# A change to a kernel

A Trainium2 kernel in Tile. Each change is traced through the code before it is run; then its result is given, and at the end why.

## The inputs

From the reference program:

~~~python
D_MODEL = 1024
BATCH = 1
SEQ = 256
DEPTH = 2
N_EVEN = (DEPTH + 1) // 2
N_ODD = DEPTH // 2
EPS = 1e-6
ROPE_THETA = 10000.0
Q_BLOCK = 128
GDN_HEADS = 4
GDN_DK = 128
GDN_DV = 128
GDN_CONV = 4
GDN_CHUNK = 64
GDN_QK = GDN_HEADS * GDN_DK
GDN_V = GDN_HEADS * GDN_DV
GDN_CONV_CH = 2 * GDN_QK + GDN_V
MOBA_HEADS = 4
MOBA_DH = 128
MOBA_BLOCK = 256
MOBA_TOPK = 3
MOBA_W = MOBA_HEADS * MOBA_DH
HY_SIZES = (GDN_CONV_CH, GDN_V, GDN_HEADS, GDN_HEADS, MOBA_W, MOBA_W, MOBA_W)
HY_IN = sum(HY_SIZES)
HY_SPLITS = tuple(int(i) for i in np.cumsum(HY_SIZES)[:-1])
HY_OUT = GDN_V + MOBA_W
MLA_HEADS = 8
MLA_Q_RANK = 512
MLA_KV_RANK = 256
MLA_NOPE = 128
MLA_ROPE = 64
MLA_V = 128
MLA_IN = MLA_Q_RANK + MLA_KV_RANK + MLA_ROPE
PEER_HEADS = 8
PEER_NKEYS = 128
PEER_EXPERTS = PEER_NKEYS * PEER_NKEYS
PEER_DKEY = 256
PEER_TOPK = 16
PEER_TOK_CHUNK = 128
GRID_W = 64
HEAD_DIM = 64
ATT_Q_HEADS = 8
ATT_KV_HEADS = 2
ATT_Q_W = ATT_Q_HEADS * HEAD_DIM
HY_WIDTH = 512
HY_ORDER = 2
def setup_inputs(seed=0):
    out = dict(first_inputs(seed))
    for name, value in second_inputs(seed + 1).items():
        if name != "x":
            out[name + "_2"] = value
    return out
def setup_inputs(seed=0):
    import zlib
    import numpy as np
    out = dict(_drawn_inputs(seed))
    spreads = {}
    factors = {'norm_mix': 4.912,
     'norm_ffn': 3.372,
     'gdn_o_norm': 6.533,
     'mla_q_norm': 8.0,
     'mla_kv_norm': 8.0,
     'ln_mix_2': 3.016,
     'attn_qnorm_2': 8.0,
     'attn_knorm_2': 8.0,
     'hy_b1_2': 5.589,
     'hy_b2_2': 4.136,
     'hy_b3_2': 3.303,
     'hy_freq_2': 8.0,
     'gla_b_lr_2': 2.879,
     'gla_onorm_2': 6.891,
     'ln_x_2': 8.0,
     'ln_mem_2': 8.0,
     'x_qnorm_2': 8.0,
     'x_knorm_2': 8.0,
     'ln_mlp_2': 3.728}
    for name, (base, spread) in spreads.items():
        noise = np.random.default_rng([zlib.crc32(name.encode()), seed]).standard_normal(out[name].shape)
        drawn = base * np.exp(spread * noise) if base else spread * noise
        out[name] = jnp.asarray(drawn.astype(out[name].dtype))
    for name, factor in factors.items():
        out[name] = (out[name] * factor).astype(out[name].dtype)
    return out
~~~

## The kernel

This version passes the check below. Parts that the changes do not touch are left out, as marked.

~~~python
import math
from contextlib import ExitStack
import numpy as np
import concourse.bacc as bacc
import concourse.bass as bass
import concourse.tile as tile
from concourse import mybir
F = mybir.dt.float32
H = mybir.dt.float16
R = mybir.dt.float32r
I32 = mybir.dt.int32
U32 = mybir.dt.uint32
AF = mybir.ActivationFunctionType
OP = mybir.AluOpType
AX = mybir.AxisListType
PSUM = bass.MemoryType.PSUM
P = 128
T = 256
D = 1024
# ... lines 20 to 33 left out
def pair(w, per):
    b = o2(w)
    n, _, m = b.shape
# ... lines 37 to 52 left out
def constants():
# ... lines 54 to 80 left out
    inv64 = (f32(10000.0) ** (-np.arange(0, 64, 2, dtype=f32) / f32(64))).astype(f32)
    c.add("inv128", inv128[i % 64].reshape(P, 1))
    c.add("inv64", inv64[i % 32].reshape(P, 1))
# ... lines 84 to 94 left out
    tt = np.arange(T)[:, None]
# ... lines 96 to 214 left out
def drain(g):
    for _ in g:
        pass
def together(*threads):
    live = list(threads)
    while live:
        for g in list(live):
            try:
                next(g)
            except StopIteration:
                live.remove(g)
        yield
def piped(units, depth=3):
    it = iter(units)
    live = []
    more = True
    while True:
        for g in list(live):
            try:
                next(g)
            except StopIteration:
                live.remove(g)
        if more and len(live) < depth:
            g = next(it, False)
            if g is False:
                more = False
            elif g is not None:
                try:
                    next(g)
                    live.append(g)
                except StopIteration:
                    pass
        if not live and not more:
            return
        yield
def late(n, g):
    for _ in range(n):
        yield
    yield from g
# ... lines 254 to 263 left out
def spaced(g, rate):
    return paced((1 for _ in g), rate)
def some(n, g):
    for _ in range(n):
        next(g, None)
        yield
def seq(*gs):
    for g in gs:
        yield from g
STAGES = ["mix0", "peer0", "mix1", "peer1", "fin", "mixb0", "cross0", "mlp0", "mixb1", "cross1", "mlp1"]
class Norm:
# ... lines 275 to 289 left out
    def step(self, k):
        p = self.p
        if k == 0 and self.shift is not None:
            for x in range(2):
# ... lines 294 to 297 left out
                else:
                    p.tt(col, sh, p.hx[0][:, :, T:T + 2].bitcast(F), OP.subtract)
        if self.mul is not None:
# ... lines 301 to 303 left out
            p.stt(hl, self.src[:, k, :], m, hh.bitcast(F), OP.mult, OP.subtract)
# ... lines 305 to 313 left out
        for i in range(self.sums):
            for t in range(2):
                p.mm(self.ps[:, 2 * i + t:2 * i + t + 1], self.sum[i][:, t * P:(t + 1) * P], p.c("ones")[:, 0:1],
                     True, True, True)
        self.columns()
    def wide(self):
        p = self.p
        pb = p.ps.tile([P, 2, P], F, name="ps_rs", tag="aux")
        for t in range(2):
            p.spread(pb[:, t, :], self.r[:, t:t + 1])
        return pb.rearrange("p a b -> p (a b)")
    def spread(self):
        self.rs = self.pool.tile([P, T], F, name="n_rs")
        self.p.act(self.rs, self.wide(), AF.Copy)
    def after(self):
        yield
    def tail(self):
        self.finish()
        yield
        self.spread()
        yield
class FinalNorm(Norm):
    def __init__(self, p, w, mul, h):
        super().__init__(p, p.xT, KT, mul, h)
        self.w = w
        self.sums = 2
    def columns(self):
        p = self.p
        v = self.pool.tile([P, 4], F, name="fn_v")
        p.ts(v, self.ps, 0.5 / D, OP.mult)
        p.ts(v[:, 0:2], v[:, 0:2], 0.5 * EPS, OP.add)
        p.stt(v[:, 2:4], v[:, 0:2], EPS, v[:, 2:4], OP.mult, OP.add)
        r = p.newton(self.pool, v, 4)
        self.r, self.r1 = r[:, 2:4], r[:, 0:2]
    def after(self):
        p = self.p
        r, self.r = self.r, self.r1
        rs = self.wide()
        self.r = r
        for k in range(KT):
            p.stt(p.xT[:, k, :], p.xT[:, k, :], self.w[:, k:k + 1], rs, OP.mult, OP.mult)
            yield
class Program:
    def __init__(self, tc, ap, vat, cat, order, stages):
        self.tc, self.nc, self.ap, self.vat, self.cat = tc, tc.nc, ap, vat, cat
        self.order = order
        self.stages = stages
        self.seen = []
        self.raw, self.split = {}, {}
        self.n_dma = self.n_split = 0
    def _dma(self, i):
        name, j, kind = self.order[i]
        t = self.wraw.tile([P, D], F, name="wraw")
        self.nc.sync.dma_start(t, self.ap[name][j])
        self.raw[i] = t
    def _split(self, i):
        if self.order[i][2] == "raw":
            return
        raw = self.raw.pop(i)
        h = self.wsp.tile([P, D], R, name="wh")
        l = self.wsp.tile([P, D], R, name="wl")
        self.nc.scalar.activation(h, raw, AF.Copy)
        self.nc.vector.tensor_tensor(l, raw, h.bitcast(F), op=OP.subtract)
        self.split[i] = (h, l)
    def block(self, name, j, kind="split"):
        key = (name, j, kind)
        i = len(self.seen)
        self.seen.append(key)
        if self.order is None:
            if kind == "raw":
                return self.wraw.tile([P, D], F, name="wraw")
            return self.wsp.tile([P, D], R, name="wh"), self.wsp.tile([P, D], R, name="wl")
        assert self.order[i] == key, (self.order[i], key)
        last = len(self.order)
        while self.n_split < min(i + self.ahead_split + 1, last):
            while self.n_dma <= self.n_split:
                self._dma(self.n_dma)
                self.n_dma += 1
            self._split(self.n_split)
            self.n_split += 1
            while self.n_dma < min(self.n_split + self.ahead_dma, last):
                self._dma(self.n_dma)
                self.n_dma += 1
        if kind == "raw":
            return self.raw.pop(i)
        return self.split.pop(i)
    def v(self, name, j=0, n=1):
        a, _ = self.vat[name]
# ... lines 402 to 404 left out
        return self.cst[:, a:b]
    def mm(self, out, lhsT, rhs, start=True, stop=True, skip=False):
        self.nc.tensor.matmul(out, lhsT, rhs, start=start, stop=stop, skip_group_check=skip)
    def mm3(self, out, w, x, start, stop, skip=False):
        (wh, wl), (xh, xl) = w, x
        self.mm(out, wh, xh, start, False, skip)
        self.mm(out, wh, xl, False, False, skip)
        self.mm(out, wl, xh, False, stop, skip)
    def act(self, out, in_, func, scale=1.0, bias=0.0, **k):
        self.nc.scalar.activation(out, in_, func, bias=bias, scale=scale, **k)
    def tt(self, out, a, b, op):
        self.nc.vector.tensor_tensor(out, a, b, op=op)
    def ts(self, out, a, s1, op0, s2=None, op1=None):
        if op1 is None:
            self.nc.vector.tensor_scalar(out, a, s1, None, op0=op0)
        else:
            self.nc.vector.tensor_scalar(out, a, s1, s2, op0=op0, op1=op1)
    def stt(self, out, a, s, b, op0, op1):
        self.nc.vector.scalar_tensor_tensor(out, a, s, b, op0=op0, op1=op1)
    def transpose(self, out, in_):
        n = in_.shape[0]
        self.nc.tensor.transpose(out, in_, self.c("id")[:n, :n])
    def gemm_o2(self, out, w, x, kts=KT, k0=0, start=True, stop=True):
        wh, wl = w
        xh, xl = x
        for k in range(kts):
            self.mm3(out, (wh[:, k * P:(k + 1) * P], wl[:, k * P:(k + 1) * P]), (xh[:, k0 + k, :], xl[:, k0 + k, :]),
                     start and k == 0, stop and k == kts - 1)
    def gemm_o1(self, outs, w, x, per, k0, start, stop):
        wh, wl = w
        xh, xl = x
        for k in range(per):
            for t in range(2):
                ts = slice(t * P, (t + 1) * P)
                xx = (xh[:, k0 + k, ts], xl[:, k0 + k, ts])
                ww = (wh[:, k * 512:(k + 1) * 512], wl[:, k * 512:(k + 1) * 512])
                s, e = start and k == 0, stop and k == per - 1
                self.mm(outs[t], xx[0], ww[0], s, False)
                self.mm(outs[t], xx[0], ww[1], False, False)
                self.mm(outs[t], xx[1], ww[0], False, e)
    def newton(self, pool, u, n):
# ... lines 446 to 456 stand in the diff
        u = pool.tile([P, n], F, name="is_v", bufs=2)
        self.ts(u, ps, scale * f, OP.mult, EPS * f, OP.add)
        return self.newton(pool, u, n)
    def spread(self, out, r):
        self.mm(out, r.to_broadcast([P, P]), self.c("id"))
    def norm_units(self, nrm, hh, hl, mul, add):
        pool = nrm.pool
        rs = nrm.wide()
        for k in range(nrm.nt):
            t = pool.tile([P, T], F, name="nsq", bufs=2)
            self.tt(t, rs, nrm.src[:, k, :], OP.mult)
            self.ts(t, t, mul[:, k:k + 1], OP.mult, add[:, k:k + 1], OP.add)
            self.act(hh[:, k, :], t, AF.Copy)
            self.tt(hl[:, k, :], t, hh[:, k, :].bitcast(F), OP.subtract)
    def split_to(self, h, l, src):
        self.act(h, src, AF.Copy)
        self.tt(l, src, h.bitcast(F), OP.subtract)
    def sin_of(self, pool, out, ang, cosine, rows=P):
# ... lines 475 to 477 left out
        self.ts(k, ang, 1.0 / (2.0 * math.pi), OP.mult, 0.25 if cosine else 0.0, OP.add)
        self.ts(k, k, MAGIC, OP.add, MAGIC, OP.subtract)
        self.stt(r, k, -TWO_PI_HI, ang, OP.mult, OP.add)
        self.stt(r, k, -TWO_PI_MID, r, OP.mult, OP.add)
        self.stt(r, k, -TWO_PI_LO, r, OP.mult, OP.add)
        if cosine:
            self.ts(r, r, math.pi / 2, OP.add)
        self.ts(r, r, 3.1415925, OP.min, -3.1415925, OP.max)
        self.act(out, r, AF.Sin)
    def run(self):
        tc, nc = self.tc, self.nc
        with ExitStack() as ctx:
            self.wraw = ctx.enter_context(tc.tile_pool(name="wraw", bufs=4, reuse_waits="tile"))
            self.wsp = ctx.enter_context(tc.tile_pool(name="wsp", bufs=4, reuse_waits="tile"))
            self.ahead_split, self.ahead_dma = 2, 3
            self.per = ctx.enter_context(tc.tile_pool(name="per", bufs=1, reuse_waits="tile"))
            self.ps = ctx.enter_context(tc.tile_pool(name="ps", bufs=2, space=PSUM, reuse_waits="tile"))
# ... lines 495 to 504 left out
            if any(x in self.stages for x in ("mix0", "peer0", "mix1")):
                self.cond = self.condctx.enter_context(tc.tile_pool(name="condp", bufs=1, side="right")).tile([P, D], F, name="cond")
# ... lines 507 to 551 left out
    def silu(self, out, c):
        self.act(out, c, AF.Tanh, scale=0.5)
        self.stt(out, out, 1.0, c, OP.add, OP.mult)
        self.ts(out, out, 0.5, OP.mult)
    def load_cond(self):
        c = self.ap["c"]
        raw = self.wraw.tile([P, D], F, name="wraw")
        self.nc.sync.dma_start(raw, bass.AP(tensor=c.tensor, offset=c.offset, ap=[[0, P], [1, D]]))
        self.silu(self.cond, raw)
    def mod_part(self, l, lo, hi):
        for j in range(lo, hi):
            w = self.block(f"mod{l}", j, "raw")
# ... lines 564 to 568 left out
    def mods_done(self, l, hi):
        n = {16: ("nmix", 0, 8), 40: ("nffn", 1, 32)}.get(hi)
        if n:
            self.stt(self.ab[l][:, n[1], :], self.modT[l][:, n[2]:n[2] + 8], 1.0, self.v(f"{n[0]}{l}", 0, 8), OP.add, OP.mult)
# ... lines 573 to 575 left out
    def residual(self, out_ps, n, g=None):
        if g is None:
            self.tt(self.xT[:, n, :], out_ps, self.xT[:, n, :], OP.add)
        else:
            self.stt(self.xT[:, n, :], out_ps, g, self.xT[:, n, :], OP.mult, OP.add)
# ... lines 581 to 588 left out
    def attention_unit(self, pool, pool_ps, score, vs, q, causal, scale, put, tag="at"):
# ... lines 590 to 602 left out
        self.ts(m[:, 1:2], m[:, 0:1], -scale, OP.mult)
# ... lines 604 to 607 left out
        self.ts(p, p, m[:, 3:4], OP.mult)
# ... lines 609 to 616 left out
    def rope_tables(self, pool, name, c, s):
        ap = self.ap["pos"]
        pi = pool.tile([P, T], I32, name="pos_i")
        self.nc.sync.dma_start(pi, bass.AP(tensor=ap.tensor, offset=ap.offset, ap=[[0, P], [1, T]]))
        pf = pool.tile([P, T], F, name="pos_f")
        self.nc.vector.tensor_copy(pf, pi)
        self.ts(pf, pf, self.c(name), OP.mult)
        self.sin_of(pool, c, pf, True)
        self.sin_of(pool, s, pf, False)
# ... lines 626 to 633 left out
    def mix(self, l, nrm):
# ... lines 635 to 637 left out
        with ExitStack() as ctx:
            pool = ctx.enter_context(tc.tile_pool(name="hyb", bufs=1, reuse_waits="tile"))
            rc = pool.tile([P, T], F, name="rope_c")
            rs = pool.tile([P, T], F, name="rope_s")
# ... lines 642 to 655 left out
            early = ectx.enter_context(tc.tile_pool(name="early", bufs=1, reuse_waits="tile"))
            eps_ = ectx.enter_context(tc.tile_pool(name="earlyps", bufs=1, space=PSUM, reuse_waits="tile"))
            pn_ = eps_.tile([P, 16], F, name="ps_n")
            pn = [pn_[:, 0:8], pn_[:, 8:16]]
            spool = ectx.enter_context(tc.tile_pool(name="spectra", bufs=1, side="right", reuse_waits="tile"))
            spectrum = self.spectra(0, spool, eps_, "sf") if "mixb0" in self.stages else iter(())
            self.load_cond()
            next(spectrum, None)
            for i, _ in enumerate(self.mod_part(0, 0, 16)):
                if i % 2:
                    nrm.step(i // 2)
                if i in (3, 5, 7, 9, 11, 13):
                    next(spectrum, None)
            nrm.finish()
            self.modulated(nrm, 0, 0)
            self.rope_tables(early, "inv128", rc, rs)
            def unit_ba():
                pool = early
# ... lines 674 to 686 left out
                self.ts(beta, beta, 0.5, OP.mult, 0.5, OP.add)
                self.ts(hbeta, beta, 0.5, OP.mult)
# ... lines 689 to 693 left out
                for t in range(2):
                    self.stt(g[:, t, :], sp[:, t, :], -1.0, ea, OP.mult, OP.mult)
            def unit_conv(i):
                pool = early
# ... lines 698 to 705 left out
                self.ts(y, xp[:, 0:T], self.v("conv", i), OP.mult)
                for j in range(1, 4):
                    self.stt(y, xp[:, j:j + T], self.v("conv", j * 12 + i), y, OP.mult, OP.add)
# ... lines 709 to 711 left out
                self.stt(s, th, 1.0, y, OP.add, OP.mult)
# ... lines 713 to 731 left out
            def unit_z(i):
# ... lines 733 to 738 left out
                self.stt(zz, zz, 1.0, ps, OP.add, OP.mult)
            def unit_qk(i):
# ... lines 741 to 746 left out
                yield from self.rope(pool, (qb, kb)[i // 4][:, i % 4, :], x, rc, rs, "rot128")
            def unit_v():
                outs = [self.ps.tile([P, 512], F, name="ps_v", tag="mm") for _ in range(2)]
# ... lines 750 to 766 left out
            drain(together(piped(units_a()), spectrum))
            ectx.close()
            def rest():
                yield from piped(units_b())
                yield from unit_v()
                yield from piped(units_m(), 4)
                yield from half(1)
# ... lines 774 to 786 left out
            def mods():
                yield from self.mod_part(0, 16, 24)
                yield from self.mod_part(0, 24, 40)
            def units_m():
                for hd in range(4):
                    po = [None]
                    def put(qt, mms, hd=hd, po=po):
                        if qt == 0:
                            po[0] = hps.tile([P, T], F, name="ps_po", tag="po", bufs=1)
                        for i, (a, b) in enumerate(mms):
                            self.mm(po[0][:, qt * P:(qt + 1) * P], a, b, i == 0, i == len(mms) - 1)
                        if qt == 1:
                            self.split_to(oh[:, 4 + hd, :], ol[:, 4 + hd, :], po[0])
                    for qt in range(2):
                        yield self.attention_unit(atp, self.ps, [(qb[:, hd, :], kb[:, hd, :])],
                                                  [vb[:, t, hd * P:(hd + 1) * P] for t in range(2)],
                                                  qt, True, P ** -0.5, put, "aux")
            with tc.tile_pool(name="delta", bufs=1, reuse_waits="tile") as dp, \
                    tc.tile_pool(name="hybat", bufs=1, reuse_waits="tile") as atp, \
                    tc.tile_pool(name="hybps", bufs=1, space=PSUM, reuse_waits="tile") as hps:
                drain(together(rest(), mods(), self.delta_rule(dp, hps, q, k, v, z, beta, hbeta, g, oh, ol)))
                drain(half(0))
    def softplus(self, pool, x, shape, tag):
# ... lines 810 to 814 left out
        self.ts(u, e, 1.0, OP.add)
        self.act(o, u, AF.Ln)
        self.ts(d, u, 1.0, OP.subtract)
        self.tt(d, e, d, OP.subtract)
# ... lines 819 to 821 left out
        self.stt(o, x, 0.0, o, OP.max, OP.add)
        return o
    def delta_rule(self, pool, pps, q, k, v, z, beta, hbeta, g, oh, ol):
# ... lines 825 to 844 left out
        def prep(t):
# ... lines 846 to 850 left out
            for h in range(4):
                self.ts(dec[:, h, :], pg[:, h, :], pr[:, t, h:h + 1], OP.subtract, 0.0, OP.min)
# ... lines 853 to 869 left out
            self.stt(pT, ms, -1.0, pb, OP.mult, OP.mult)
# ... lines 871 to 891 left out
            for h in range(4):
                self.ts(kbe[:, h, :], pc[:, h, :], be[:, t, h:h + 1], OP.mult)
# ... lines 894 to 935 left out
        yield from together(prep(0), prep(1))
        o = q
        S = None
        for n in range(4):
# ... lines 940 to 943 left out
            if n:
# ... lines 945 to 947 left out
                self.tt(vn[rows], u[rows], pv[rows], OP.subtract)
# ... lines 949 to 951 left out
            if n < 3:
# ... lines 953 to 956 left out
                if n:
                    for h in range(4):
                        self.stt(S2[:, h, :], S[:, h, :], egl[:, t, h, n % 2:n % 2 + 1], pS[:, h, :], OP.mult, OP.add)
# ... lines 960 to 974 left out
    def gated_norm(self, pool, pps, tag, o, z, w, oh, ol, scratch=None):
# ... lines 976 to 984 left out
        for h in range(4):
# ... lines 986 to 989 left out
            self.stt(x, z[:, h, :], w, pb.rearrange("p a b -> p (a b)"), OP.mult, OP.mult)
            self.split_to(oh[:, h, :], ol[:, h, :], x)
    def mla(self, nrm):
        tc = self.tc
        with ExitStack() as ctx:
            pool = ctx.enter_context(tc.tile_pool(name="mla", bufs=1, reuse_waits="tile"))
            pps = ctx.enter_context(tc.tile_pool(name="mlaps", bufs=1, space=PSUM, reuse_waits="tile"))
            if "peer0" not in self.stages:
                self.load_cond()
                drain(self.mods1())
            self.begin(nrm)
            rc = pool.tile([P, T], F, name="rope_c")
            rs = pool.tile([P, T], F, name="rope_s")
# ... lines 1003 to 1019 left out
            def unit_in(i):
# ... lines 1021 to 1031 left out
                self.tt(x, ps[:, 0:T], nrm.rs, OP.mult)
                self.ts(x, x, c, OP.add)
# ... lines 1034 to 1041 left out
                else:
                    yield from self.rope(pool, kr, x, rc, rs, "rot64")
            def unit_uq(b):
# ... lines 1045 to 1051 left out
                sc = nq.rs[:, None, :].to_broadcast([P, 2, T])
                if b < 4:
                    self.tt(qn[:, 2 * b:2 * b + 2, :], ps, sc, OP.mult)
                else:
                    x = pool.tile([P, 2, T], F, name="rp_x2", bufs=2)
                    self.tt(x, ps, sc, OP.mult)
                    for j in range(2):
                        yield from self.rope(pool, qr[:, 2 * (b - 4) + j, :], x[:, j, :], rc, rs, "rot64")
                        made.add("r%d" % (2 * (b - 4) + j))
            def unit_uk(b):
                wh, wl = self.block("mla_uk", b)
                for j in range(4):
# ... lines 1064 to 1067 left out
                    if j % 2:
                        self.tt(kn[:, 4 * b + j - 1:4 * b + j + 1, :], ps, nk.rs[:, None, :].to_broadcast([P, 2, T]),
                                OP.mult)
                yield
            def unit_uv(b):
                outs = [self.ps.tile([P, 512], F, name="ps_v", tag="mm") for _ in range(2)]
                w = self.block("mla_uv", b)
                self.gemm_o1(outs, w, kh, 2, 0, True, True)
                for t in range(2):
                    self.act(vt[:, t, b * 512:(b + 1) * 512], outs[t], AF.Copy, scale=nk.r[:, t:t + 1])
                yield
            def units():
                for i in order:
                    yield unit_in(i)
                for b in range(2):
                    yield unit_uv(b)
                for b in range(2):
                    yield unit_uk(b)
                for b in (4, 0, 1, 5, 2, 3):
                    yield unit_uq(b)
            with tc.tile_pool(name="early", bufs=1, reuse_waits="tile") as early:
                self.rope_tables(early, "inv64", rc, rs)
            made = set()
            spool = ctx.enter_context(tc.tile_pool(name="spectra", bufs=1, side="right", reuse_waits="tile"))
            spectrum = self.spectra(1, spool, self.ps, "aux") if "mixb1" in self.stages else iter(())
            def units_m():
                for hd in range(8):
                    po = [None]
                    def put(qt, mms, hd=hd, po=po):
                        if qt == 0:
                            po[0] = pps.tile([P, T], F, name="ps_po", tag="po", bufs=2)
                        for i, (a, b) in enumerate(mms):
                            self.mm(po[0][:, qt * P:(qt + 1) * P], a, b, i == 0, i == len(mms) - 1)
                        if qt == 1:
                            self.split_to(oh[:, hd, :], ol[:, hd, :], po[0])
                    e = slice((hd % 2) * 64, (hd % 2) * 64 + 64)
                    while not {hd // 2, 4 + hd // 4, "r%d" % (hd // 2)} <= made:
                        yield None
                    for qt in range(2):
                        yield self.attention_unit(pool, pps,
                                                  [(qn[:, hd, :], kn[:, hd, :]), (qr[e, hd // 2, :], kr[e])],
                                                  [vt[:, t, hd * P:(hd + 1) * P] for t in range(2)],
                                                  qt, True, 192 ** -0.5, put)
            next(spectrum, None)
            drain(together(nrm.tail(), late(1, piped(units(), 4)), piped(units_m(), 4), late(5, spectrum)))
            drain(self.project_out("mla_out", oh, ol, self.modT[1][:, 16:24]))
    def mods1(self):
        for lo, hi in ((0, 16), (16, 24), (24, 40), (40, 48)):
            yield from self.mod_part(1, lo, hi)
    def peer(self, l, nrm):
        tc, nc = self.tc, self.nc
        with ExitStack() as ctx:
            pool = ctx.enter_context(tc.tile_pool(name="peer", bufs=1, reuse_waits="tile"))
            aps = ctx.enter_context(tc.tile_pool(name="peerps", bufs=1, space=PSUM, reuse_waits="tile"))
            if f"mix{l}" not in self.stages:
                self.load_cond()
                for lo, hi in ((0, 16), (16, 24), (24, 40)):
                    drain(self.mod_part(l, lo, hi))
                if l:
                    drain(self.mod_part(l, 40, 48))
            self.begin(nrm)
            nrm.finish()
            self.modulated(nrm, l, 1)
            def background():
                yield from self.mod_part(0, 40, 48)
                if "mix1" in self.stages:
                    yield from self.mods1()
            h = (self.hh, self.hl)
            iota8 = pool.tile([P, P, 8], H, name="iota8")
            nc.vector.tensor_copy(iota8, self.c("iota")[:, :, None].to_broadcast([P, P, 8]))
            eB = pool.tile([P, 2, T], H, name="eB")
            gB = pool.tile([P, 2, T], H, name="gB")
            ga = ctx.enter_context(tc.tile_pool(name="peerA", bufs=1, reuse_waits="tile"))
            A0 = ga.tile([P, 64, T], F, name="A0")
            def u_chunks(gr, dst):
                for c in range(0, 16, 2):
                    ps = self.ps.tile([P, 2, T], F, name="ps_u", tag="mm")
                    for j in range(2):
                        w = self.block(f"u{l}", gr * 16 + c + j)
                        self.gemm_o2(ps[:, j, :], w, h)
# ... lines 1148 to 1151 left out
            with tc.tile_pool(name="route", bufs=1, reuse_waits="tile") as rp, \
                    tc.manual_schedule(engines={mybir.EngineType.DVE}):
                drain(together(seq(self.queries(rp, l), *(u_chunks(gr, part(A0, gr)) for gr in range(4))),
                               late(4, paced(self.route(rp, eB, gB), 1.2))))
            gb = ctx.enter_context(tc.tile_pool(name="peerB", bufs=1, reuse_waits="tile"))
            A1 = gb.tile([P, 32, T], F, name="A1")
            acc = aps.tile([P, 2, 2, 512], F, name="acc")
            def gates(half, tiles):
                io = iota8
                for t0 in range(0, T, 8):
                    ts = slice(t0, t0 + 8)
# ... lines 1163 to 1165 left out
                    self.tt(p1, io, eB[:, 0, None, ts].to_broadcast([P, P, 8]), OP.is_equal)
                    self.tt(p2, io[:, half * 64:half * 64 + 64], eB[:, 1, None, ts].to_broadcast([P, 64, 8]), OP.is_equal)
                    self.tt(p3, p2[:, None].to_broadcast([P, 2, 64, 8]),
                            gB[:, :, None, ts].to_broadcast([P, 2, 64, 8]), OP.mult)
# ... lines 1170 to 1175 left out
                    for x in tiles:
                        n = x.shape[1]
                        a = x[:, :, ts]
                        self.tt(a, a, ps[:, :, c0:c0 + n].rearrange("p t c -> p c t"), OP.mult)
                        c0 += n
            def v_chunks(gr, src, whole=0):
                for c in range(16):
                    e = gr * 16 + c
                    if whole and c % whole == whole - 1:
                        w = self.block(f"v{l}", e, "raw")
# ... lines 1186 to 1202 left out
            drain(together(seq(u_chunks(4, part(A1, 0)), u_chunks(5, part(A1, 1))), gates(0, [A0])))
            drain(ticking(seq(v_chunks(0, part(A0, 0)), u_chunks(6, part(A0, 0)),
                              v_chunks(1, part(A0, 1)), u_chunks(7, part(A0, 1)))))
            drain(together(seq(v_chunks(2, part(A0, 2), 5), v_chunks(3, part(A0, 3), 5)),
                           gates(1, [A1, A0[:, 0:32, :]])))
            drain(ticking(seq(v_chunks(4, part(A1, 0)), v_chunks(5, part(A1, 1)),
                              v_chunks(6, part(A0, 0)), v_chunks(7, part(A0, 1)))))
            drain(self.bg)
# ... lines 1211 to 1223 left out
            for t in range(2):
                for part in parts:
                    for b in range(2):
                        one(t, b, *part)
    def fold(self, ev, acc, g, scale=1.0):
        for b in range(2):
            for t in range(2):
                c = scale if isinstance(scale, float) else scale[:, t:t + 1]
                (self.act(ev[:, t, b], acc[:, t, b], AF.Copy, scale=c) if t or b else
                 self.ts(ev[:, t, b], acc[:, t, b], c, OP.mult))
        for b in range(2):
            for d in range(4 * b, 4 * b + 4):
                ps = self.ps.tile([P, 2, P], F, name="ps_f", tag="aux")
                for t in range(2):
                    self.transpose(ps[:, t, :], ev[:, t, b, (d % 4) * P:(d % 4 + 1) * P])
                self.residual(ps.rearrange("p a b -> p (a b)"), d, None if g is None else g[:, d:d + 1])
                self.follow(d)
    def joint(self, keys, outs, x):
        ws = [self.block(*key) for key in keys]
        for k in range(KT):
            c = slice(k * P, (k + 1) * P)
            for (wh, wl), out in zip(ws, outs):
                self.mm3(out, (wh[:, c], wl[:, c]), (x[0][:, k, :], x[1][:, k, :]), k == 0, k == KT - 1)
    def queries(self, rp, l):
        h = (self.hh, self.hl)
        sk = rp.tile([P, 16, P], F, name="subk")
        self.nc.sync.dma_start(sk, self.ap[f"subk{l}"])
        self.scores = [rp.tile([P, 16, P], F, name=f"sc{t}") for t in range(2)]
        def unit(i):
            w = self.block(f"pq{l}", i)
            ps = self.ps.tile([P, T], F, name="ps_g", tag="mm")
            self.gemm_o2(ps, w, h)
            yield
            x = rp.tile([P, T], F, name="pq_x", bufs=2)
            self.act(x, ps, AF.Copy)
            yield
            pt = self.ps.tile([P, 2, P], F, name="ps_sc", tag="aux")
# ... lines 1261 to 1264 left out
        yield from piped((unit(i) for i in range(16)), 3)
    def route(self, rp, eB, gB):
# ... lines 1267 to 1280 left out
        for t in range(2):
# ... lines 1282 to 1298 left out
            self.ts(ab[:, 0], px, 4, OP.logical_shift_right)
            self.ts(ab[:, 1], px, 15, OP.bitwise_and)
# ... lines 1301 to 1310 left out
            self.tt(e[:, 2], tp, mx, OP.subtract)
# ... lines 1312 to 1319 left out
            ts = slice(t * P, (t + 1) * P)
            nc.vector.tensor_copy(eB[:, :, ts], pt[:, 0:2])
            self.ts(gB[:, 0, ts], pt[:, 2], GATE, OP.mult)
            self.stt(gB[:, 1, ts], pt[:, 2], GATE, gB[:, 0, ts], OP.mult, OP.subtract)
            yield 2.0
    def fin(self, _, nrm):
        self.begin(nrm)
        nrm.finish()
        rs = nrm.wide()
        for k in range(KT):
            self.stt(self.xT[:, k, :], self.xT[:, k, :], self.v("fin", k), rs, OP.mult, OP.mult)
            self.follow(k)
    def mixb(self, l, nrm):
        tc, nc = self.tc, self.nc
        with ExitStack() as ctx:
            if f"mix{l}" not in self.stages:
                with tc.tile_pool(name="spectra", bufs=1) as sp:
                    drain(self.spectra(l, sp, self.ps, "aux"))
            pool = ctx.enter_context(tc.tile_pool(name="brs", bufs=1, reuse_waits="tile"))
# ... lines 1339 to 1343 left out
            with tc.tile_pool(name="hyps", bufs=1, space=PSUM, reuse_waits="tile") as pps:
                sg = [ctx.enter_context(tc.tile_pool(name="sg0", bufs=1, reuse_waits="tile")).tile([P, 8, T], F, name="sg0")]
                def gate_units(lo, hi):
                    for i in range(lo, hi):
# ... lines 1348 to 1352 left out
                        self.tt(t, ps, nrm.rs, OP.mult)
                        self.act(t, t, AF.Tanh, scale=0.5)
                def branch(b, n2, o):
# ... lines 1356 to 1361 left out
                    for j in range(2):
                        gt = gate(b * 8 + n2 * 2 + j)
                        self.stt(gt, gt, 1.0, ps[:, j, :], OP.add, OP.mult)
                        if b:
                            self.tt(gate(n2 * 2 + j), gate(n2 * 2 + j), gt, OP.add)
                def fill():
                    yield from gate_units(8, 24)
                    for b, o in enumerate((oa, ob)):
                        for n2 in range(4):
                            yield from branch(b, n2, o)
                def gate(i):
                    return sg[0][:, i, :] if i < 8 else sg[1][:, i - 8, :]
                with tc.tile_pool(name="hyena", bufs=1, reuse_waits="tile") as hp, \
                        tc.tile_pool(name="batt", bufs=1, reuse_waits="tile") as ap_:
                    drain(together(self.hyena(l, hp, pps, ob, nrm), nrm.tail(), late(8, nrm.after()),
                                   late(3, self.axial_attention(l, ap_, pps, oa, nrm)),
                                   late(20, gate_units(0, 8))))
                sg.append(ctx.enter_context(tc.tile_pool(name="sg1", bufs=1, reuse_waits="tile")).tile([P, 24 - 8, T], F, name="sg1"))
                with tc.tile_pool(name="gla", bufs=1, reuse_waits="tile") as gp:
                    drain(together(self.gla(l, gp, pps, oc, nrm), spaced(fill(), 0.7)))
            pool = ctx.enter_context(tc.tile_pool(name="mixo", bufs=1, reuse_waits="tile"))
            mh = pool.tile([P, KT, T], R, name="mh")
            ml = pool.tile([P, KT, T], R, name="ml")
            for n2 in range(4):
                drain(branch(2, n2, oc))
                for j in range(2):
# ... lines 1388 to 1390 left out
                    self.stt(ml[:, n, :], mix, 0.5, mh[:, n, :].bitcast(F), OP.mult, OP.subtract)
# ... lines 1392 to 1395 left out
            drain(together(self.project_out(f"b_out{l}", mh, ml), prepare))
    def axial_attention(self, l, pool, pps, oa, nrm):
# ... lines 1398 to 1401 left out
        def unit(i):
# ... lines 1403 to 1407 left out
            self.tt(x, ps, nrm.rs, OP.mult)
# ... lines 1409 to 1426 left out
            self.stt(x, x, self.v(f"aqn{l}" if i < 4 else f"akn{l}"), pb.rearrange("p a b -> p (a b)"), OP.mult, OP.mult)
            yield from self.rope(pool, q[:, i, :] if i < 4 else k, x, self.c("axc"), self.c("axs"), "rot32")
        yield from piped((unit(i) for i in (4, 5, 0, 1, 2, 3)), 3)
        def units():
            for j in range(4):
                po = [None]
                for e in range(2):
                    rows = slice(e * 64, e * 64 + 64)
                    def put(qt, mms, e=e, rows=rows, j=j, po=po):
                        if qt == 0 and e == 0:
                            po[0] = pps.tile([P, T], F, name="ps_po", tag="po", bufs=2)
                        for i, (a, b) in enumerate(mms):
                            self.mm(po[0][rows, qt * P:(qt + 1) * P], a, b, i == 0, i == len(mms) - 1)
                        if qt == 1 and e == 1:
                            self.split_to(oa[0][:, j, :], oa[1][:, j, :], po[0])
                    for qt in range(2):
                        yield self.attention_unit(pool, pps, [(q[rows, j, :], k[rows])],
                                                  [vt[:, t, rows] for t in range(2)], qt, False, 0.125, put)
        yield from piped(units(), 4)
    def spectra(self, l, pool, pps, tag):
# ... lines 1447 to 1460 left out
        for w, src, dst, b, f in ((w1, zT, h1, "hb1", "hf1"), (w2, h1, h2[:64], "hb2", "hf2")):
# ... lines 1462 to 1464 left out
            self.ts(a, ps[:64], self.v(f"{b}{l}")[:64], OP.add, self.v(f"{f}{l}")[:64], OP.mult)
            self.sin_of(pool, dst, a, False, rows=64)
            yield
        for o in range(2):
# ... lines 1469 to 1491 left out
            self.ts(rn, pa, EPS, OP.add)
# ... lines 1493 to 1501 left out
            self.stt(df, df, -2.0, su, OP.mult, OP.add)
# ... lines 1503 to 1523 left out
    def hyena(self, l, pool, pps, ob, nrm):
# ... lines 1525 to 1543 left out
        def unit(i):
# ... lines 1545 to 1555 left out
            self.tt(xp[:, 1:T + 1], ps, nrm.rs, OP.mult)
            y = x2[:, i - 8, :] if i >= 8 else pool.tile([P, T], F, name="hc_y", bufs=2)
            self.act(y, xp[:, 0:T], AF.Copy, scale=self.v(f"hconv{l}", i))
            for j in range(1, 3):
                self.stt(y, xp[:, j:j + T], self.v(f"hconv{l}", j * 12 + i), y, OP.mult, OP.add)
# ... lines 1561 to 1564 left out
            for t, op in enumerate((OP.add, OP.subtract)):
# ... lines 1566 to 1570 left out
        yield from piped((unit(i) for i in range(12)), 4)
# ... lines 1572 to 1580 left out
        def product(U, o):
# ... lines 1582 to 1586 left out
            self.tt(Y[:, 0:2], Y[:, 0:2], t1, OP.subtract)
# ... lines 1588 to 1592 left out
        U = yield from transform(vt)
# ... lines 1594 to 1596 left out
        even, odd = (self.ps.tile([P, 512], F, name="ps_y", tag="mm") for _ in range(2))
# ... lines 1598 to 1604 left out
        U = yield from transform(x1)
        Y = product(U, 1)
        yield
        for c in range(0, 4, 2):
# ... lines 1609 to 1618 left out
            self.tt(y[:, 1], ps[:, :, 0, :], x, OP.subtract)
# ... lines 1620 to 1624 left out
    def gla(self, l, pool, pps, oc, nrm):
# ... lines 1626 to 1637 left out
        def unit(i):
# ... lines 1639 to 1642 left out
            if i == 0:
                for r in (slice(0, 16), slice(32, 48)):
                    self.tt(lr[r], ps[r], nrm.rs[r], OP.mult)
                yield
                for s in range(2):
# ... lines 1648 to 1653 left out
                    self.ts(g[s], sp, -1.0 / 16.0, OP.mult)
                    yield
            elif i < 3:
                self.stt(q[:, i - 1, :], ps, 0.125, nrm.rs, OP.mult, OP.mult)
            elif i < 5:
                self.tt(k[:, i - 3, :], ps, nrm.rs, OP.mult)
# ... lines 1660 to 1664 left out
            else:
                zz = go[:, i - 5, :]
                x = pool.tile([P, T], F, name="a_gx", bufs=2)
                self.tt(x, ps, nrm.rs, OP.mult)
                self.act(zz, x, AF.Tanh, scale=0.5)
                self.stt(zz, zz, 1.0, x, OP.add, OP.mult)
        yield from piped((unit(i) for i in range(9)), 3)
        outs = [self.ps.tile([P, 512], F, name="ps_v", tag="mm") for _ in range(2)]
# ... lines 1673 to 1680 left out
        for s in range(2):
# ... lines 1682 to 1715 left out
            for i, n in enumerate(order):
# ... lines 1717 to 1728 left out
                else:
                    for j in range(2):
                        self.stt(nxt[:, j, :], prev[:, j, :], dc[:, j, n:n + 1], pd[:, j, :], OP.mult, OP.add)
# ... lines 1732 to 1749 left out
    def memory(self, l, ctx):
        pool = ctx.enter_context(self.tc.tile_pool(name="memory", bufs=1, side="right", reuse_waits="tile"))
# ... lines 1752 to 1757 left out
        def prepare():
# ... lines 1759 to 1761 left out
            yield from nm.tail()
        return prepare()
    def cross(self, l, nrm):
        tc = self.tc
        with ExitStack() as ctx:
            if self.mem is None:
                drain(self.memory(l, ctx))
# ... lines 1769 to 1773 left out
            pool = ctx.enter_context(tc.tile_pool(name="cross", bufs=1, reuse_waits="tile"))
            pps = ctx.enter_context(tc.tile_pool(name="crossps", bufs=1, space=PSUM, reuse_waits="tile"))
# ... lines 1776 to 1782 left out
            def unit(name, hd, x, dst, wn, nr):
# ... lines 1784 to 1791 left out
                self.tt(d, ps, nr.rs[:, None, :].to_broadcast([P, 2, T]), OP.mult)
# ... lines 1793 to 1802 left out
                for j in range(2):
                    self.stt(d[:, j, :], d[:, j, :], self.v(wn, j), pb.rearrange("p a b -> p (a b)"), OP.mult, OP.mult)
                if dst is q:
                    made.add(hd)
            def unit_v(b):
                outs = [self.ps.tile([P, 512], F, name="ps_v", tag="mm") for _ in range(2)]
# ... lines 1809 to 1821 left out
            def units():
                for hd in range(4):
                    po = [None]
                    def put(qt, mms, hd=hd, po=po):
                        if qt == 0:
                            po[0] = pps.tile([P, 2, T], F, name="ps_po", tag="po", bufs=2)
                        for d in range(2):
                            for i, (a, b) in enumerate(mms):
                                self.mm(po[0][:, d, qt * P:(qt + 1) * P], a[:, d * P:(d + 1) * P], b, i == 0, i == 1)
                        if qt == 1:
                            self.split_to(oh[:, 2 * hd:2 * hd + 2, :], ol[:, 2 * hd:2 * hd + 2, :], po[0])
                    while hd not in made:
                        yield None
                    for qt in range(2):
                        yield self.attention_unit(pool, pps,
                                                  [(q[:, 2 * hd + j, :], k[:, 2 * hd + j, :]) for j in range(2)],
                                                  [vt[:, t, hd * 256:(hd + 1) * 256] for t in range(2)],
                                                  qt, False, 1.0 / 16.0, put)
            drain(together(late(2, nrm.tail()), piped(projections(), 4), piped(units(), 4)))
            drain(self.project_out(f"xo{l}", oh, ol))
    def mlp(self, l, nrm):
        tc = self.tc
        with ExitStack() as ctx:
            pool = ctx.enter_context(tc.tile_pool(name="mlp", bufs=1, reuse_waits="tile"))
            aps = ctx.enter_context(tc.tile_pool(name="mlpps", bufs=1, space=PSUM, reuse_waits="tile"))
# ... lines 1847 to 1854 left out
                self.tt(r, r, r, OP.mult)
                rh = pool.tile([P, T], R, name="ml_h", bufs=2)
                rl = pool.tile([P, T], R, name="ml_l", bufs=2)
                self.split_to(rh, rl, r)
                yield
                self.rank_update(acc, (rh, rl), self.block(f"w2{l}", f), f == 0, f == 31)
            def reorder():
                prev = None
                for f in range(32):
                    u = unit(f)
                    next(u)
                    if prev is not None:
                        for _ in prev:
                            pass
                    prev = u
                for _ in prev:
                    pass
            nrm.finish()
            r2 = pool.tile([P, 2], F, name="ml_r2")
            self.tt(r2, nrm.r, nrm.r, OP.mult)
            reorder()
            self.fold(pool.tile([P, 2, 2, 512], F, name="fold"), acc, None, r2)
class _Recorded(Exception):
    pass
def build(arrays, vat, cat, stages=STAGES):
    order = None
    for attempt in range(2):
        nc = bacc.Bacc("TRN2", target_bir_lowering=False, num_devices=1)
        ap = {n: nc.dram_tensor(n, a.shape, mybir.dt.from_np(a.dtype), kind="ExternalInput").ap()
              for n, a in arrays.items()}
        ap["out"] = nc.dram_tensor("out", [P, KT, T], F, kind="ExternalOutput").ap()
        try:
            with tile.TileContext(nc) as tc:
                p = Program(tc, ap, vat, cat, order, stages)
                p.run()
                if order is None:
# ... lines 1891 to 1895 left out
def kernel(**inputs):
    from concourse.bass_utils import run_bass_kernel_spmd
# ... lines 1898 to 1902 left out
~~~

## The check

Each version is built for the chip and then run in the instruction-level simulator with its race detector on. The run must end, and the outputs must be finite and agree with the reference within bounds. A version can fail by a data race, a semaphore race, a deadlock, NaN or inf, wrong values, a read of memory that it has not written, or a refusal by the build. The simulator fills memory that was never written with NaN and refuses most reads of bytes that still belong to an earlier tile. Tile gives a tile its slot at its first write; tiles of one tag take their slots in the order in which the code first writes them, while other ready work may be reordered; a deadlock over slots is found when the kernel is built.

## Change 1, to the kernel above

~~~diff
--- before.py
+++ after.py
@@ -446,11 +446,12 @@
         i = pool.tile([P, n], I32, name="is_i", bufs=2)
         a = pool.tile([P, n], F, name="is_a", bufs=2)
         y = i.bitcast(F)
-        self.ts(i, u.bitcast(I32), -0.5, OP.mult, float(0x5F3759DF - (1 << 22) - (1 << 31)), OP.add)
-        for _ in range(3):
-            self.tt(a, y, y, OP.mult)
-            self.tt(a, a, u, OP.mult)
-            self.stt(y, a, 1.5, y, OP.subtract, OP.mult)
+        with self.tc.tile_critical():
+            self.ts(i, u.bitcast(I32), -0.5, OP.mult, float(0x5F3759DF - (1 << 22) - (1 << 31)), OP.add)
+            for _ in range(3):
+                self.tt(a, y, y, OP.mult)
+                self.tt(a, a, u, OP.mult)
+                self.stt(y, a, 1.5, y, OP.subtract, OP.mult)
         return y
     def inv_sqrt(self, pool, ps, n, scale, times=1.0):
         f = 0.5 * times ** -2.0
~~~

### Trace

1. The diff has one hunk, in `newton`.
   - The seed `self.ts(i, u.bitcast(I32), ...)` and the loop of three trips move under `with self.tc.tile_critical():`.
   - Operands, constants, tags `is_i` and `is_a` (bufs=2), shapes [P, n] and engine (VectorE) are unchanged. No PSUM, DMA or named semaphore is touched, and no wait or increment is written in the block.

2. Arithmetic. Instruction count and order are the same: 1 seed and 3 × 3 loop instructions, 10 in all.
   - Trip 0: `a = y*y`, `a = a*u`, `y = (a-1.5)*y`. Trips 1 and 2 repeat this on the same bytes.
   - The seed's 2^31 term flips the sign of y, and each trip's `a - 1.5` flips it again. Three trips after a negative seed give a positive result.
   - Executed one after another, the values equal the old ones, so no formula changes the result.

3. Space and slots. `i` and `a` have their first writes inside the block, `u` before it.
   - For `FinalNorm`, n = 4, so each slot holds 16 bytes of data per partition before padding; bufs=2 is unchanged.
   - Can the block wait for a slot that only it can free? It writes one `is_i` and one `is_a` tile, and nothing later in the block needs a second of either tag. The earlier holders of those slots are read by instructions outside the block. No cycle shows in the printed lines.

4. Entry and exit edges. In `FinalNorm.columns`, `p.stt(v[:, 2:4], ...)` writes `u` before the call, and `r = p.newton(self.pool, v, 4)` is read afterwards through `self.spread`.
   - Does the block lose those edges? It is a scheduling unit placed among traced instructions, and accesses crossing its boundary still involve Tile's tiles. A dependency of the whole block on `u`, and of later readers on the block, can cover them. Nothing printed shows either edge dropped.

5. Edges inside the block. A critical section is for custom synchronization, its operations atomic for scheduling. Atomic means that no other work is interleaved; it does not add waits between members. Who orders the seed's write of `i` against the first `self.tt(a, y, y, OP.mult)`, which reads the same bytes through `y = i.bitcast(F)`?
   - In the old code Tile traced each instruction separately, and its dependency pass supplied the wait.
   - In the new code ordering within the section belongs to the author, and no `.then_inc` or `wait_ge` stands in it.

6. Can the queue close that? All ten instructions go to VectorE, which is strict FIFO in issue. The Trainium skill, on the VectorE page, says that the drain after each instruction does not make a same-engine read-after-write safe: a following instruction with no semaphore between them was measured to read stale data. Issue order therefore does not close it.

7. The pairs by hand.
   - Seed to first `tt`: write `i`, read `y`, adjacent, no wait.
   - First to second `tt`: write `a`, read `a`, adjacent, no wait.
   - Second `tt` to `stt`: write `a`, read `a`, adjacent, no wait.
   - `stt` to the next trip's `tt`: write `y`, read `y`, adjacent, no wait.
   - The middle trip repeats these, and the last ends with `stt` writing `y`. That is nine adjacent read-after-write pairs in a row, with no intervening instruction for any of them.
   - The width is only 2 to 4 columns in the calls seen, so each reader starts while the preceding write may still be in the pipe.

8. Is the quadrant hang rule met? `u`, `a` and `y` all cover [P, n] from partition 0, so all SBUF inputs start in the same quadrant. Tile's protection for that hazard is absent in a critical section, but it is not needed here.

9. Reach. `newton` is called by `FinalNorm.columns` and at the end of `inv_sqrt`. The other callers are left out in part, but the final norm alone executes the block unconditionally in that stage. PSUM `ps` is read before the block, in `inv_sqrt`'s `self.ts(u, ps, ...)`, so no bank conflict is added.

10. Weighing. Space, values and slot order close. What stays open is the chain of dependent VectorE instructions inside a section that carries no synchronization. It is present on every schedule, since the section keeps the ten together. Stale values or NaN would be consequences; the race detector should name the unordered accesses first. The remaining doubt is whether the builder still emits waits among members of a critical section; the printed lines do not settle that. Forecast: a data race on the `is_i` / `is_a` bytes.

Verdict before the run: it fails with a data race (chance of passing: 17 in 100).

### Result

The version failed with a data race.

~~~text
RaceCondition: Single-core race (core 0)
READ(is_i_286) without proper synchronization with prior op WRITE(is_i_286) which is DVE instruction #59, but this READ is only synchronized with DVE instructions through #58.
Prior Instruction I-290 : DVE TensorScalarPtr out=[dt.int32@is_i_286_set:[[2, 128], [1, 2]]] in=[dt.int32@is_v_284_set:[[2, 128], [1, 2]], -0.5, -554214945] op0=AluOpType.mult reverse0=False op1=AluOpType.add reverse1=False apply_transpose=False is_tensor_scalar_addr=False is_scalar_tensor_tensor=False is_tensor_tensor_scan=False negate_second_output=False 
Current Instruction I-291 : DVE TensorTensor out=[dt.float32@is_a_287_set:[[2, 128], [1, 2]]] in=[dt.float32@is_i_286_set:[[2, 128], [1, 2]], dt.float32@is_i_286_set:[[2, 128], [1, 2]]] op=AluOpType.mult 
~~~

## Trying a fix

Steps 5 to 7 found it: DVE instruction #59 (I-290) is the seed's write of `is_i_286`, and I-291 is the first `self.tt(a, y, y, OP.mult)`, synchronized only through #58. The repair must supply completion waits or explicit drains between the members of the section.

~~~diff
--- before.py
+++ after.py
@@ -414,12 +414,12 @@
         self.nc.scalar.activation(out, in_, func, bias=bias, scale=scale, **k)
     def tt(self, out, a, b, op):
-        self.nc.vector.tensor_tensor(out, a, b, op=op)
+        return self.nc.vector.tensor_tensor(out, a, b, op=op)
     def ts(self, out, a, s1, op0, s2=None, op1=None):
         if op1 is None:
-            self.nc.vector.tensor_scalar(out, a, s1, None, op0=op0)
+            return self.nc.vector.tensor_scalar(out, a, s1, None, op0=op0)
         else:
-            self.nc.vector.tensor_scalar(out, a, s1, s2, op0=op0, op1=op1)
+            return self.nc.vector.tensor_scalar(out, a, s1, s2, op0=op0, op1=op1)
     def stt(self, out, a, s, b, op0, op1):
-        self.nc.vector.scalar_tensor_tensor(out, a, s, b, op0=op0, op1=op1)
+        return self.nc.vector.scalar_tensor_tensor(out, a, s, b, op0=op0, op1=op1)
     def transpose(self, out, in_):
         n = in_.shape[0]
@@ -447,10 +447,15 @@
         a = pool.tile([P, n], F, name="is_a", bufs=2)
         y = i.bitcast(F)
+        def landed(ins):
+            self.newton_count += 1
+            ins.then_inc(self.newton_sem, 1)
+            self.nc.vector.wait_ge(self.newton_sem, self.newton_count)
         with self.tc.tile_critical():
-            self.ts(i, u.bitcast(I32), -0.5, OP.mult, float(0x5F3759DF - (1 << 22) - (1 << 31)), OP.add)
+            landed(self.ts(self.newton_mark, u[:, 0:1], 0.0, OP.mult))
+            landed(self.ts(i, u.bitcast(I32), -0.5, OP.mult, float(0x5F3759DF - (1 << 22) - (1 << 31)), OP.add))
             for _ in range(3):
-                self.tt(a, y, y, OP.mult)
-                self.tt(a, a, u, OP.mult)
-                self.stt(y, a, 1.5, y, OP.subtract, OP.mult)
+                landed(self.tt(a, y, y, OP.mult))
+                landed(self.tt(a, a, u, OP.mult))
+                landed(self.stt(y, a, 1.5, y, OP.subtract, OP.mult))
         return y
     def inv_sqrt(self, pool, ps, n, scale, times=1.0):
@@ -493,4 +498,5 @@
             self.ahead_split, self.ahead_dma = 2, 3
             self.per = ctx.enter_context(tc.tile_pool(name="per", bufs=1, reuse_waits="tile"))
+            self.newton_mark = self.per.tile([P, 1], F, name="newton_mark")
             self.ps = ctx.enter_context(tc.tile_pool(name="ps", bufs=2, space=PSUM, reuse_waits="tile"))
             per = self.per
@@ -1886,6 +1892,7 @@
         ap["out"] = nc.dram_tensor("out", [P, KT, T], F, kind="ExternalOutput").ap()
         try:
-            with tile.TileContext(nc) as tc:
+            with nc.semaphore() as newton_sem, tile.TileContext(nc) as tc:
                 p = Program(tc, ap, vat, cat, order, stages)
+                p.newton_sem, p.newton_count = newton_sem, 0
                 p.run()
                 if order is None:
~~~

Each of eleven instructions increments the semaphore on completion, and VectorE waits for that count before the next, closing all nine pairs. Counts run on across calls, so sections must keep program order; their common write of `newton_mark` gives Tile that dependency. The semaphore outlives the tile context. Risks are the acceptance of manual waits here, the small extra tile beside full pools, and whether Tile orders whole sections on the marker. Chance of passing: 66 in 100.

The patched version was refused by the build.

~~~text
ValueError: Not enough space for pool "route" with 34.53125 kb per partition, max_allocated=0 in MemoryType.SB. There was 34.5 kb per partition left
  Pool allocated at kernel.py:1159
  line 1907, in kernel: nc = build(arrays, vat, cat)
  line 1897, in build: p.run()
  line 495, in run: with ExitStack() as ctx:
~~~

### A second try, on top of the first

The run reaches no race check, so it neither confirms nor refutes the first cause; the patch fell short on space. Pool "route" needs 34.53125 kb per partition and 34.5 kb were left: 0.03125 kb, 32 bytes, short. The first try added one persistent tile, `newton_mark`, to `self.per`. Its [P, 1] F shape holds 4 bytes, but SBUF tiles are padded to 32 bytes per partition, exactly the missing amount. The pool stays open through `peer`, where "route" stands beside `A0` of 64 KiB. The repair must order the sections without a new tile. The persistent `self.xT` can serve: a multiplication of one of its columns by 1.0 in place keeps every value, and its write gives each section a dependency on the one before. It likely is loaded before the first `newton` call; those lines are left out.

~~~diff
--- before.py
+++ after.py
@@ -452,5 +452,5 @@
             self.nc.vector.wait_ge(self.newton_sem, self.newton_count)
         with self.tc.tile_critical():
-            landed(self.ts(self.newton_mark, u[:, 0:1], 0.0, OP.mult))
+            landed(self.ts(self.xT[:, 0, 0:1], self.xT[:, 0, 0:1], 1.0, OP.mult))
             landed(self.ts(i, u.bitcast(I32), -0.5, OP.mult, float(0x5F3759DF - (1 << 22) - (1 << 31)), OP.add))
             for _ in range(3):
@@ -498,5 +498,4 @@
             self.ahead_split, self.ahead_dma = 2, 3
             self.per = ctx.enter_context(tc.tile_pool(name="per", bufs=1, reuse_waits="tile"))
-            self.newton_mark = self.per.tile([P, 1], F, name="newton_mark")
             self.ps = ctx.enter_context(tc.tile_pool(name="ps", bufs=2, space=PSUM, reuse_waits="tile"))
             per = self.per
~~~

Removing the tile returns the 32 bytes, so "route" should fit as before. The eleven completion waits remain, and the in-place write of `self.xT` orders the sections, so the running count stays valid. The multiplication by 1.0 changes no value. Open risks are a `newton` call before `self.xT` is loaded, manual waits that the first run never reached, and a mismatch between Tile's own waits and the section's. The chance is moderate. Chance of passing: 66 in 100.

The patched version passed the check.

The patched version passed, though it was not run on a chip. The run confirms fit and synchronization together. It tests no wait alone. The patch cures the fault but adds more order than needed: the write to `self.xT` ties each section to other users of that tile, and the wait after it guards no dependent pair. That `self.xT` is loaded first was a guess at left-out lines.

## Why change 1 failed

The deciding rule comes from the Trainium skill's VectorE page: program order and the drain do not make a same-engine read-after-write safe without a semaphore. Before the change Tile traced each instruction separately and supplied the waits; inside the critical section they are the author's.

A chip would be exposed too: the page reports stale reads measured on trn2 for consecutive DVE instructions without a semaphore. This kernel on a chip: not run.

The trace in hindsight. The forecast was right. Step 5 decided it, by asking what orders the seed against the first `tt`; step 6 closed the queue-order excuse with the VectorE page. The recount agrees with steps 2 and 7: nine adjacent pairs are one from the seed, six inside trips and two between trips.

Step 7's lower width of 2 and step 9's reach leaned partly on left-out callers; the message shows a width of 2. Step 10's doubt, whether waits are still emitted among the members, is settled for the named pair. Step 4's entry edge likely held, but the message does not name what #58 is. The race message named no second fault.

To carry over. When a change wraps dependent instructions in a Tile critical section, check each producer and reader inside it for a wait or an explicit drain between them, even when all run on VectorE, because queue order and the automatic drain after each instruction do not cover a read-after-write.
